# Rework of a tiled fp16 matmul-minus-tensor kernel: pair-packed fp32 transposes, two-tile groups, in-place subtraction, and a fixed program order for loads, casts, PE work and stores

A Trainium2 kernel in Tile, reviewed for correctness before it was run.

## The reference

~~~python
import numpy as np
def setup_inputs():
    batch, m, k, n = 16, 512, 1024, 768
    return {
        "x": np.random.randn(batch, m, k).astype(np.float32),
        "weight": np.random.randn(k, n).astype(np.float32),
        "sub_value": np.random.randn(batch, m, n).astype(np.float32),
    }
def reference(x: np.ndarray, weight: np.ndarray, sub_value: np.ndarray) -> np.ndarray:
    return (np.matmul(x, weight) - sub_value).astype(np.float32)
import numpy as _np_drawn
_drawn = setup_inputs
def setup_inputs():
    _np_drawn.random.seed(147538502)
    return _drawn()
~~~

## The kernel before

This version passed the check below.

~~~python
from contextlib import ExitStack
import concourse.bass as bass
import concourse.tile as tile
from concourse import bass_utils, mybir
from concourse._compat import with_exitstack
from concourse.masks import make_identity
P = 128
F32 = mybir.dt.float32
F16 = mybir.dt.float16
@with_exitstack
def kernel_body(
    ctx: ExitStack,
    tc: tile.TileContext,
    x: bass.AP,
    weight: bass.AP,
    sub_value: bass.AP,
    out: bass.AP,
):
    nc = tc.nc
    x_flat = x.flatten_outer_dims()
    sub_flat = sub_value.flatten_outer_dims()
    out_flat = out.flatten_outer_dims()
    M_TOT, K = x_flat.shape
    _, N = weight.shape
    assert M_TOT % P == 0
    assert K % P == 0
    n_mtiles = M_TOT // P
    n_ktiles = K // P
    SUP = 4
    assert n_mtiles % SUP == 0
    n_sup = n_mtiles // SUP
    x_sup_ap = x_flat.rearrange("(s p j) k -> s p j k", p=P, j=SUP)
    sub_sup_ap = sub_flat.rearrange("(s p j) n -> s p j n", p=P, j=SUP)
    out_sup_ap = out_flat.rearrange("(s p j) n -> s p j n", p=P, j=SUP)
    n_splits = []
    n0 = 0
    while n0 < N:
        w = min(512, N - n0)
        n_splits.append((n0, w))
        n0 += w
    T_AHEAD = 6
    C_AHEAD = 9
    X_AHEAD = 3
    const_pool = ctx.enter_context(tc.tile_pool(name="const", bufs=1))
    w_stage_pool = ctx.enter_context(tc.tile_pool(name="w_stage", bufs=2))
    w_pool = ctx.enter_context(tc.tile_pool(name="w_pool", bufs=1))
    x_pool = ctx.enter_context(tc.tile_pool(name="x_pool", bufs=X_AHEAD + 1))
    x16_pool = ctx.enter_context(tc.tile_pool(name="x16_pool", bufs=6))
    xt_pool = ctx.enter_context(tc.tile_pool(name="xt_pool", bufs=T_AHEAD + 2))
    sub_pool = ctx.enter_context(tc.tile_pool(name="sub_pool", bufs=3))
    out_pool = ctx.enter_context(tc.tile_pool(name="out_pool", bufs=2))
    psum_t_pool = ctx.enter_context(tc.tile_pool(name="psum_t", bufs=4, space=bass.MemoryType.PSUM))
    psum_o_pool = ctx.enter_context(tc.tile_pool(name="psum_o", bufs=2, space=bass.MemoryType.PSUM))
    identity = const_pool.tile([P, P], F16)
    make_identity(nc, identity)
    w_sb = w_pool.tile([P, n_ktiles, N], F16)
    x_tiles: dict[int, bass.AP] = {}
    def load_x_sup(s):
        t = x_pool.tile([P, SUP, K], F32, tag="x", name="x_tile")
        x_tiles[s] = t
        nc.sync.dma_start(out=t, in_=x_sup_ap[s])
    sub_tiles: dict[int, bass.AP] = {}
    def load_sub_sup(s):
        t = sub_pool.tile([P, SUP, N], F32, tag="sub", name="sub_tile")
        sub_tiles[s] = t
        nc.sync.dma_start(out=t, in_=sub_sup_ap[s])
    load_x_sup(0)
    for kt in range(n_ktiles):
        w_stage = w_stage_pool.tile([P, N], F32, name="w_stage")
        nc.sync.dma_start(out=w_stage, in_=weight[kt * P : (kt + 1) * P, :])
        nc.vector.tensor_copy(out=w_sb[:, kt], in_=w_stage)
    for s in range(1, X_AHEAD + 1):
        if s < n_sup:
            load_x_sup(s)
    load_sub_sup(0)
    if n_sup > 1:
        load_sub_sup(1)
    x16_tiles: dict[int, bass.AP] = {}
    xt_tiles: dict[int, bass.AP] = {}
    def do_cast(mi):
        s, j = divmod(mi, SUP)
        t = x16_pool.tile([P, K], F16, name="x16_tile")
        x16_tiles[mi] = t
        nc.scalar.copy(out=t, in_=x_tiles[s][:, j])
    def do_transpose(mi):
        x16_tile = x16_tiles.pop(mi)
        xt_tile = xt_pool.tile([P, n_ktiles, P], F16, name="xt_tile")
        xt_tiles[mi] = xt_tile
        psum_t = psum_t_pool.tile([P, n_ktiles, P], F16, name="psum_t")
        for kt in range(n_ktiles):
            nc.tensor.transpose(
                psum_t[:, kt, :],
                x16_tile[:, kt * P : (kt + 1) * P],
                identity,
            )
        nc.scalar.copy(out=xt_tile, in_=psum_t)
    out_tiles: dict[int, bass.AP] = {}
    def do_matmul(mi):
        s, j = divmod(mi, SUP)
        xt_tile = xt_tiles.pop(mi)
        psum_o = psum_o_pool.tile([P, N], F32, name="psum_o")
        for n0, nw in n_splits:
            for kt in range(n_ktiles):
                nc.tensor.matmul(
                    psum_o[:, n0 : n0 + nw],
                    xt_tile[:, kt, :],
                    w_sb[:, kt, n0 : n0 + nw],
                    start=(kt == 0),
                    stop=(kt == n_ktiles - 1),
                )
        if j == 0:
            out_tiles[s] = out_pool.tile([P, SUP, N], F32, name="out_tile")
        nc.vector.tensor_tensor(
            out=out_tiles[s][:, j],
            in0=psum_o,
            in1=sub_tiles[s][:, j],
            op=mybir.AluOpType.subtract,
        )
        if j == SUP - 1:
            nc.sync.dma_start(out=out_sup_ap[s], in_=out_tiles.pop(s))
    for mi in range(min(C_AHEAD, n_mtiles)):
        do_cast(mi)
    for mi in range(min(T_AHEAD, n_mtiles)):
        do_transpose(mi)
    for mi in range(n_mtiles):
        s, j = divmod(mi, SUP)
        if j == 0:
            if s + X_AHEAD + 1 < n_sup:
                load_x_sup(s + X_AHEAD + 1)
            if s + 2 < n_sup:
                load_sub_sup(s + 2)
        if mi + C_AHEAD < n_mtiles:
            do_cast(mi + C_AHEAD)
        if mi + T_AHEAD < n_mtiles:
            do_transpose(mi + T_AHEAD)
        do_matmul(mi)
_INS = ['x', 'weight', 'sub_value']
_OUTS = [((16, 512, 768), 'float32')]
def kernel(**inputs):
    import numpy as _np
    import concourse.bacc as _bacc
    import concourse.tile as _tile
    from concourse import mybir as _mybir
    from concourse.bass_utils import run_bass_kernel_spmd as _run
    nc = _bacc.Bacc("TRN2", target_bir_lowering=False, num_devices=1)
    arrays, args = {}, []
    for name in _INS:
        a = _np.ascontiguousarray(inputs[name])
        if a.dtype.kind in "iu":
            a = a.astype(_np.int64)
        arrays[f"in_{name}_dram"] = a
        args.append(nc.dram_tensor(f"in_{name}_dram", a.shape, _mybir.dt.from_np(a.dtype), kind="ExternalInput").ap())
    for i, (shape, dtype) in enumerate(_OUTS):
        dt = _mybir.dt.from_np(_np.dtype(dtype))
        args.append(nc.dram_tensor(f"out_{i}_dram", shape, dt, kind="ExternalOutput").ap())
    with _tile.TileContext(nc) as tc:
        kernel_body(tc, *args)
    r = _run(nc, [arrays], core_ids=[0])
    got = tuple(r.results[0][f"out_{i}_dram"] for i in range(len(_OUTS)))
    return got[0]
~~~

## The change

The rewrite aims to keep TensorE dense by weaving the transposes of a later row tile between the matmuls of the current one. It halves the transpose count by viewing fp16 pairs as fp32 words, and regroups the weight rows so that the even and odd columns of each transposed block match. The subtraction result overwrites the loaded `sub_value` tile, which removes the separate output buffers. Smaller groups of two row tiles and `tc.keep_in_program_order` fix the prefetch distance and the order on each engine.

~~~diff
--- before.py
+++ after.py
@@ -6,8 +6,12 @@
 from concourse.masks import make_identity
 P = 128
 F32 = mybir.dt.float32
 F16 = mybir.dt.float16
+J = 2
+D = 6
+TA = 2
+CA = 2
 @with_exitstack
 def kernel_body(
     ctx: ExitStack,
     tc: tile.TileContext,
@@ -16,125 +20,144 @@
     sub_value: bass.AP,
     out: bass.AP,
 ):
     nc = tc.nc
+    keep = tc.keep_in_program_order
     x_flat = x.flatten_outer_dims()
     sub_flat = sub_value.flatten_outer_dims()
     out_flat = out.flatten_outer_dims()
     M_TOT, K = x_flat.shape
     _, N = weight.shape
-    assert M_TOT % P == 0
-    assert K % P == 0
-    n_mtiles = M_TOT // P
-    n_ktiles = K // P
-    SUP = 4
-    assert n_mtiles % SUP == 0
-    n_sup = n_mtiles // SUP
-    x_sup_ap = x_flat.rearrange("(s p j) k -> s p j k", p=P, j=SUP)
-    sub_sup_ap = sub_flat.rearrange("(s p j) n -> s p j n", p=P, j=SUP)
-    out_sup_ap = out_flat.rearrange("(s p j) n -> s p j n", p=P, j=SUP)
-    n_splits = []
-    n0 = 0
-    while n0 < N:
-        w = min(512, N - n0)
-        n_splits.append((n0, w))
-        n0 += w
-    T_AHEAD = 6
-    C_AHEAD = 9
-    X_AHEAD = 3
+    n_mt = M_TOT // P
+    n_g = n_mt // J
+    n_kt = K // P
+    NS = N // 2
+    x_g = x_flat.rearrange("(g p j) k -> g p j k", p=P, j=J)
+    sub_g = sub_flat.rearrange("(g p j) n -> g p j n", p=P, j=J)
+    out_g = out_flat.rearrange("(g p j) n -> g p j n", p=P, j=J)
+    w_c = weight.rearrange("(c p r) n -> c p r n", p=P, r=2)
+    n_c = K // (2 * P)
     const_pool = ctx.enter_context(tc.tile_pool(name="const", bufs=1))
-    w_stage_pool = ctx.enter_context(tc.tile_pool(name="w_stage", bufs=2))
+    w_stage_pool = ctx.enter_context(tc.tile_pool(name="w_stage", bufs=n_c))
     w_pool = ctx.enter_context(tc.tile_pool(name="w_pool", bufs=1))
-    x_pool = ctx.enter_context(tc.tile_pool(name="x_pool", bufs=X_AHEAD + 1))
-    x16_pool = ctx.enter_context(tc.tile_pool(name="x16_pool", bufs=6))
-    xt_pool = ctx.enter_context(tc.tile_pool(name="xt_pool", bufs=T_AHEAD + 2))
-    sub_pool = ctx.enter_context(tc.tile_pool(name="sub_pool", bufs=3))
-    out_pool = ctx.enter_context(tc.tile_pool(name="out_pool", bufs=2))
-    psum_t_pool = ctx.enter_context(tc.tile_pool(name="psum_t", bufs=4, space=bass.MemoryType.PSUM))
-    psum_o_pool = ctx.enter_context(tc.tile_pool(name="psum_o", bufs=2, space=bass.MemoryType.PSUM))
-    identity = const_pool.tile([P, P], F16)
-    make_identity(nc, identity)
-    w_sb = w_pool.tile([P, n_ktiles, N], F16)
-    x_tiles: dict[int, bass.AP] = {}
-    def load_x_sup(s):
-        t = x_pool.tile([P, SUP, K], F32, tag="x", name="x_tile")
-        x_tiles[s] = t
-        nc.sync.dma_start(out=t, in_=x_sup_ap[s])
-    sub_tiles: dict[int, bass.AP] = {}
-    def load_sub_sup(s):
-        t = sub_pool.tile([P, SUP, N], F32, tag="sub", name="sub_tile")
-        sub_tiles[s] = t
-        nc.sync.dma_start(out=t, in_=sub_sup_ap[s])
-    load_x_sup(0)
-    for kt in range(n_ktiles):
-        w_stage = w_stage_pool.tile([P, N], F32, name="w_stage")
-        nc.sync.dma_start(out=w_stage, in_=weight[kt * P : (kt + 1) * P, :])
-        nc.vector.tensor_copy(out=w_sb[:, kt], in_=w_stage)
-    for s in range(1, X_AHEAD + 1):
-        if s < n_sup:
-            load_x_sup(s)
-    load_sub_sup(0)
-    if n_sup > 1:
-        load_sub_sup(1)
-    x16_tiles: dict[int, bass.AP] = {}
-    xt_tiles: dict[int, bass.AP] = {}
-    def do_cast(mi):
-        s, j = divmod(mi, SUP)
+    x_pool = ctx.enter_context(tc.tile_pool(name="x_pool", bufs=6))
+    x16_pool = ctx.enter_context(tc.tile_pool(name="x16_pool", bufs=4))
+    xt_pool = ctx.enter_context(tc.tile_pool(name="xt_pool", bufs=4))
+    so_pool = ctx.enter_context(tc.tile_pool(name="so_pool", bufs=11))
+    psum_t_pool = ctx.enter_context(tc.tile_pool(name="psum_t", bufs=2, space=bass.MemoryType.PSUM))
+    psum_o_pool = ctx.enter_context(tc.tile_pool(name="psum_o", bufs=3, space=bass.MemoryType.PSUM))
+    ident = const_pool.tile([P, P], F32)
+    make_identity(nc, ident)
+    w_sb = w_pool.tile([P, n_c, 2, N], F16)
+    x_t = {}
+    so_t = {}
+    x16_t = {}
+    xt_t = {}
+    ps_t = {}
+    po_t = {}
+    def load_w(c):
+        st = w_stage_pool.tile([P, 2, N], F32, name="w_stage")
+        keep(nc.sync.dma_start(out=st, in_=w_c[c]))
+        keep(nc.vector.tensor_copy(out=w_sb[:, c], in_=st))
+    def load_x(g, js=None):
+        if g not in x_t:
+            x_t[g] = x_pool.tile([P, J, K], F32, name="x_tile")
+        if js is None:
+            keep(nc.sync.dma_start(out=x_t[g], in_=x_g[g]))
+        else:
+            keep(nc.sync.dma_start(out=x_t[g][:, js], in_=x_g[g][:, js]))
+    def load_sub(g):
+        so_t[g] = so_pool.tile([P, J, N], F32, name="so_tile")
+        keep(nc.sync.dma_start(out=so_t[g], in_=sub_g[g]))
+    def store(g):
+        keep(nc.sync.dma_start(out=out_g[g], in_=so_t.pop(g)))
+    def cast(mi):
+        g, j = divmod(mi, J)
         t = x16_pool.tile([P, K], F16, name="x16_tile")
-        x16_tiles[mi] = t
-        nc.scalar.copy(out=t, in_=x_tiles[s][:, j])
-    def do_transpose(mi):
-        x16_tile = x16_tiles.pop(mi)
-        xt_tile = xt_pool.tile([P, n_ktiles, P], F16, name="xt_tile")
-        xt_tiles[mi] = xt_tile
-        psum_t = psum_t_pool.tile([P, n_ktiles, P], F16, name="psum_t")
-        for kt in range(n_ktiles):
-            nc.tensor.transpose(
-                psum_t[:, kt, :],
-                x16_tile[:, kt * P : (kt + 1) * P],
-                identity,
-            )
-        nc.scalar.copy(out=xt_tile, in_=psum_t)
-    out_tiles: dict[int, bass.AP] = {}
-    def do_matmul(mi):
-        s, j = divmod(mi, SUP)
-        xt_tile = xt_tiles.pop(mi)
-        psum_o = psum_o_pool.tile([P, N], F32, name="psum_o")
-        for n0, nw in n_splits:
-            for kt in range(n_ktiles):
-                nc.tensor.matmul(
-                    psum_o[:, n0 : n0 + nw],
-                    xt_tile[:, kt, :],
-                    w_sb[:, kt, n0 : n0 + nw],
-                    start=(kt == 0),
-                    stop=(kt == n_ktiles - 1),
-                )
-        if j == 0:
-            out_tiles[s] = out_pool.tile([P, SUP, N], F32, name="out_tile")
-        nc.vector.tensor_tensor(
-            out=out_tiles[s][:, j],
-            in0=psum_o,
-            in1=sub_tiles[s][:, j],
-            op=mybir.AluOpType.subtract,
-        )
-        if j == SUP - 1:
-            nc.sync.dma_start(out=out_sup_ap[s], in_=out_tiles.pop(s))
-    for mi in range(min(C_AHEAD, n_mtiles)):
-        do_cast(mi)
-    for mi in range(min(T_AHEAD, n_mtiles)):
-        do_transpose(mi)
-    for mi in range(n_mtiles):
-        s, j = divmod(mi, SUP)
-        if j == 0:
-            if s + X_AHEAD + 1 < n_sup:
-                load_x_sup(s + X_AHEAD + 1)
-            if s + 2 < n_sup:
-                load_sub_sup(s + 2)
-        if mi + C_AHEAD < n_mtiles:
-            do_cast(mi + C_AHEAD)
-        if mi + T_AHEAD < n_mtiles:
-            do_transpose(mi + T_AHEAD)
-        do_matmul(mi)
+        x16_t[mi] = t
+        keep(nc.scalar.copy(out=t, in_=x_t[g][:, j]))
+    def transposes(mi):
+        def start():
+            ps_t[mi] = psum_t_pool.tile([P, K], F16, name="psum_t")
+        def fin():
+            xt = xt_pool.tile([P, K], F16, name="xt_tile")
+            xt_t[mi] = xt
+            keep(nc.scalar.copy(out=xt, in_=ps_t.pop(mi)))
+            x16_t.pop(mi)
+        def one(c):
+            def f():
+                if c == 0:
+                    start()
+                keep(nc.tensor.transpose(
+                    ps_t[mi].bitcast(F32)[:, c * P : (c + 1) * P],
+                    x16_t[mi].bitcast(F32)[:, c * P : (c + 1) * P],
+                    ident,
+                ))
+                if c == n_c - 1:
+                    fin()
+            return f
+        return [one(c) for c in range(n_c)]
+    def matmuls(mi):
+        def one(kt):
+            def f():
+                if kt == 0:
+                    po_t[mi] = psum_o_pool.tile([P, 2, 512], F32, name="psum_o")
+                c, r = divmod(kt, 2)
+                lhsT = xt_t[mi][:, 2 * P * c + r : 2 * P * (c + 1) : 2]
+                for h in range(2):
+                    keep(nc.tensor.matmul(
+                        po_t[mi][:, h, :NS],
+                        lhsT,
+                        w_sb[:, c, r, h * NS : (h + 1) * NS],
+                        start=(kt == 0),
+                        stop=(kt == n_kt - 1),
+                    ))
+            return f
+        return [one(kt) for kt in range(n_kt)]
+    def finish(mi):
+        g, j = divmod(mi, J)
+        o = so_t[g][:, j].rearrange("p (h n) -> p h n", h=2)
+        keep(nc.vector.tensor_tensor(
+            out=o, in0=po_t.pop(mi)[:, :, :NS], in1=o, op=mybir.AluOpType.subtract
+        ))
+    load_x(0, 0)
+    load_w(0)
+    load_x(0, 1)
+    for c in range(1, n_c):
+        load_w(c)
+    load_x(1)
+    load_x(2)
+    load_sub(0)
+    load_x(3)
+    load_sub(1)
+    def transfers(g):
+        if g + 4 < n_g:
+            load_x(g + 4)
+        if g + 2 < n_g:
+            load_sub(g + 2)
+        if g - (D - 4) >= 0:
+            store(g - (D - 4))
+    for mi in range(TA):
+        cast(mi)
+        for f in transposes(mi):
+            f()
+    for mi in range(TA, CA + TA):
+        cast(mi)
+    for mi in range(n_mt):
+        if mi % J == 0:
+            transfers(mi // J)
+        mm = matmuls(mi)
+        tr = transposes(mi + TA) if mi + TA < n_mt else []
+        per = max(1, n_kt // len(tr)) if tr else 1
+        for kt in range(n_kt):
+            mm[kt]()
+            if tr and kt % per == per - 1:
+                tr.pop(0)()
+        if mi + CA + TA < n_mt:
+            cast(mi + CA + TA)
+        finish(mi)
+    for g in range(n_g - (D - 4), n_g):
+        store(g)
 _INS = ['x', 'weight', 'sub_value']
 _OUTS = [((16, 512, 768), 'float32')]
 def kernel(**inputs):
     import numpy as _np
~~~

## The check

The check is the build for the chip, then a run in the instruction-level simulator with its race detector on. The run must end, and the outputs must be finite and agree with the reference within bounds. The ways it can end:

A. it passes
B. a data race: two accesses to the same memory (SBUF, PSUM or DRAM) that nothing orders, a PSUM bank conflict among them
C. a semaphore race: a wait that different increments can meet, or an increment or clear that is not ordered with a wait and can change what the wait sees
D. deadlock or hang: instructions wait on each other for ever, whether the build finds the cycle, the simulator stops, or the run times out
E. NaN or inf turns up in an output or on the way
F. wrong values: finite, but they differ from the reference by more than the check allows
G. a read of memory that was never written or still holds another tile's data, or an access out of bounds
H. the build refuses the kernel: no space, an operand or instruction that the hardware rules do not allow, or a check of the builder such as low-precision accumulation
I. the chip stops the program with an error

## The review, before the run

**Sizes.** M_TOT is 8192, K 1024 and N 768. That gives n_mt = 64, n_g = 32, n_kt = 8, n_c = 4 and NS = 384.

**Packed transpose (riskiest idea).**
- `x16_t[mi].bitcast(F32)[:, c*P:(c+1)*P]` takes words holding x[m, 256c+2q] and x[m, 256c+2q+1].
- After the transpose, partition q has x[m, 256c+2q+r] at fp16 column 256c+2m+r.
- `lhsT = xt_t[mi][:, 2*P*c + r : 2*P*(c+1) : 2]` picks exactly 128 columns for r = 0 and for r = 1.
- The weight view `"(c p r) n -> c p r n"` puts row 256c+2q+r on partition q of `w_sb[:, c, r]`. The contraction indices agree.
- Input, output and identity are all fp32. The Trainium skill's PSUM page says transposes write the input dtype uncast, so the bits should survive.
- Finite fp16 values cannot make an fp32 exponent of all ones, so no packed word is NaN or inf. Even an fp32 product with the identity would be exact.
- Only flushing of denormals would lose data. It needs a high half below 2^-17 in magnitude, about 25 of the 4M packed words.

**PSUM.**
- `psum_t` is 2 KiB, one bank, with 2 bufs. `psum_o` `[P, 2, 512]` F32 is two banks, with 3 bufs. The total is 8 banks, an exact fit.
- The h = 0 and h = 1 groups are open together but lie in different banks, so `start=(kt == 0)` in one cannot clear the other's bits. The interleaved transposes use a third bank.
- `finish` reads only `[:, :, :NS]`, so the unwritten columns 384..511 are never touched.

**Slots, taking strict program order as the worst case.**
- x (6 bufs): `load_x(g + 4)` at trip mi = 2g reuses the slot of x(g-2). Casts have by then reached tile 2g+3, so that tile is finished.
- x16 (4): `cast(mi+4)` reuses x16(mi), whose transposes ran in the prologue or at trip mi-2.
- xt (4): the write of xt(mi+2) reuses xt(mi-2), whose matmuls ended two trips earlier.
- psum_t (2): tile mi+2 reuses mi, already copied by `fin`.
- psum_o (3): tile mi reuses mi-3, already subtracted.
- so (11): at most five are live. `load_sub(g+2)` reuses so(g-9), whose store was issued at transfers(g-7).
- w_stage: 4 loads into 4 bufs.

**Queue cycles.** On sync, `store(g-2)` waits for `finish(2g-3)`. That work needs only x, weight and sub tiles issued earlier. On ScalarE the order is `fin(mi+2)` then `cast(mi+4)`, and `fin(mi+2)` needs x16(mi+2), cast two trips before. VectorE does the four weight casts and then the subtractions. There is no backward edge.

**Loop counts.** `per` is 8//4 = 2, so transposes pop at kt = 1, 3, 5, 7, all four. With no tiles left, `tr` is empty and `per` is unused. Stores cover 0..29 in the loop and 30, 31 after it. Each pop from `so_t`, `ps_t`, `po_t` and `x16_t` follows its last use.

**Group 0 load.** Two DMAs fill disjoint halves of x(0), and each cast reads the half it needs. Tile tracks both.

**In-place subtract.** `out=o` and `in1=o` are the same pattern, so each element is read before it is replaced. Only one input is in PSUM. The store depends on both halves, and slot reuse waits for the store.

**SBUF.** 0.5 + 24 + 12 + 48 + 8 + 8 + 66 KiB is about 167 KiB. The Trainium skill's SBUF page gives about 208 KiB usable.

**Layout and numerics.** The x, sub and out views use the same (g p j) map. fp16 operands with fp32 accumulation match the version that passed. The odd fp16 start (r = 1) meets 2-byte element alignment.

**Least trust.** The fp32 bitcast on whole tiles through `nc.tensor.transpose` comes first, both for acceptance by the builder and for bit-exactness. The second is `keep` around every instruction, though the program order itself is a valid schedule.

Chances: A 87%, B 2%, C 1%, D 3%, E 1%, F 3%, G 1%, H 2%, I 0%.

Forecast: A.

## The result

The version passed the check. It also gave the right result on a Trainium2 chip.

## Which parts matter

Each of these was run through the same check:

- the change without its part at lines 25 to 136 (from `assert M_TOT % P == 0`) of the kernel before: passed the check

## Why

The rewrite changes the data layout and the schedule together, and most of the risky places are closed by a line of the code.

**Packed transpose.** A word of `x16_t[mi].bitcast(F32)` holds x at k = 256c+2q and 256c+2q+1. After the transpose, partition q has both values for each row m, so `xt_t[mi][:, 2 * P * c + r : 2 * P * (c + 1) : 2]` selects k = 256c+2q+r. The view `weight.rearrange("(c p r) n -> c p r n", p=P, r=2)` puts the same k on partition q of `w_sb[:, c, r]`. Had the old row map `weight[kt * P : (kt + 1) * P, :]` stayed, each contraction step would pair 127 of its 128 rows wrongly and give finite wrong values (not run).

The move has to keep the bits. The Trainium skill's PSUM page says that a PE transpose writes the input dtype uncast. No finite fp16 pair forms an fp32 NaN or infinity.

**Banks.** `psum_t` takes one bank times 2 and `psum_o` two banks times 3, so all eight are used. A fourth `psum_o` buffer would need ten banks (not run).

The four transposes of a tile share one bank in disjoint columns. Nothing accumulates there, so clearing the written-bits does no harm.

The two halves of an output accumulate in turn, and each restarts with `start=(kt == 0)`. The shape `[P, 2, 512]` puts them in different banks. Packed as `[P, 768]`, the second half would start inside the first half's bank, at column 384. Its start would clear the first half's bits, and its output would cross a bank edge (not run).

**In-place output and the sync queue.** `finish` reads and writes the same pattern `o`, so each element is read before it is replaced. `store(g)` depends on both halves of the tile.

In `transfers(g)`, `load_sub(g + 2)` stands before `store(g - (D - 4))`, which is `store(g - 2)`. With 11 buffers the load takes the slot of tile g-9, whose store was issued in `transfers(g - 7)`. By this count five buffers are the fewest that work in this order (not run). With four, `load_sub(4)` in `transfers(2)` would need the slot of tile 0. That slot is released by `store(0)`, which comes later in the same call on the same ordered queue, so the two could never finish (not run).

**Other slots.**
- `load_x(g + 4)` reuses x(g-2), after the casts have reached tile 2g+3.
- `cast(mi + CA + TA)` reuses the x16 slot of tile mi, transposed two trips earlier or in the prologue.
- The write of xt for tile mi+2 reuses tile mi-2, whose matmuls are done.
- `psum_t` for tile mi+2 reuses tile mi, which `fin` has already copied out.

`per` is 8 // 4 = 2, so all four transposes are issued within the trip.

**What is not settled.** The run without the part from `assert M_TOT % P == 0` restores the old body and passes. It shows only that the new constants and the `keep` binding are harmless. No run isolates the packed transpose, the in-place subtraction or the fixed order. The passing runs also do not show whether packed words that are fp32 denormals keep their bits. About 25 such words are expected, and the allowed error is not stated.

## On a chip

The stated chip result was right, so for that run the packed transpose and the exact eight-bank fit held on silicon within the bounds. A simulator pass alone would have left open the handling of arbitrary fp16 bit pairs in an fp32 transpose, for which the skill's PSUM page gives only the uncast rule. Nothing shown gives the speed on a chip, or whether denormal words survive bit for bit.

## The review in hindsight

The forecast was right. Two steps decided it. One was the index check that puts k = 256c+2q+r on partition q in both `lhsT` and `w_sb`. The other was the slot count, which places every reuse after an already issued last use, above all "`load_sub(g+2)` reuses so(g-9), whose store was issued at transfers(g-7)".

There are two small flaws. The review says "`keep` around every instruction", but `make_identity(nc, ident)` is not wrapped; its order before the first transpose comes from the ordinary tile dependency.

The PSUM section never treats the four transposes that share one `psum_t` bank. They are safe because they use disjoint columns and nothing accumulates on them.

"Even an fp32 product with the identity would be exact" holds as arithmetic for normal words, and the review names denormals as the exception. Nothing shown says how the array forms such a product, so the cited uncast rule for transposes is the firmer ground.

## What to carry to other kernels

When two narrow elements are moved as one wider word, write down the index on each partition afterwards and check that the other operand's view uses the same interleave. When accumulation groups that each begin with a start are interleaved, confirm that they lie in different PSUM banks or different quadrants, because a start clears the written-bits of its whole bank in the quadrants it writes. When program order on a queue is fixed, compare each load's slot with the position of the store that frees it: the store must be issued earlier on that queue.
